# A change to a kernel

A Trainium2 kernel in raw Bass. Each change is traced through the code before it is run; then its result is given, and at the end why.

## The inputs

From the reference program:

~~~python
D_MODEL = 1024
BATCH = 1
SEQ = 256
DEPTH = 2
HEAD_DIM = 64
N_HEADS_A = 8
N_HEADS_B = 8
D_A = N_HEADS_A * HEAD_DIM
D_B = N_HEADS_B * HEAD_DIM
D_MIX = D_A + D_B
D_IN = 4 * D_A + 4 * D_B
SPLIT_POINTS = (D_A, 2 * D_A, 3 * D_A, 4 * D_A,
                4 * D_A + D_B, 4 * D_A + 2 * D_B, 4 * D_A + 3 * D_B)
DILATED_PATTERNS = ((128, 1), (512, 4), (2048, 16))
MOBA_BLOCK = 256
MOBA_TOPK = 3
MOBA_QCHUNK = 128
ROPE_THETA = 500000.0
ROPE_DIM = HEAD_DIM // 4
RMS_EPS = 1e-6
NEG_INF = -1e30
GRID_W = 64
CTX_LEN = 256
N_SUB = 3
D_FF = 2816
NA_HEADS = 8
NA_HEAD_DIM = 64
NA_KH = 8
NA_KW = 16
ML_HEADS = 4
ML_HEAD_DIM = 128
ML_CHUNK = 128
ROPE_THETA_2 = 10000.0
SG_CHUNK = 128
SG_WIDTH = 2048
SG_GROUPS = 8
NA_WIDTH = NA_HEADS * NA_HEAD_DIM
ML_WIDTH = ML_HEADS * ML_HEAD_DIM
MIX_WIDTH = NA_WIDTH + ML_WIDTH
N_GATES = 4 * ML_HEADS
P_EVEN = 3 * NA_WIDTH + 4 * ML_WIDTH + N_GATES
N_EVEN = (DEPTH + 1) // 2
N_ODD = DEPTH // 2
EPS = 1e-6
def setup_inputs(seed=0):
    out = dict(first_inputs(seed))
    for name, value in second_inputs(seed + 1).items():
        if name != "x":
            out[name + "_2"] = value
    return out
def setup_inputs(seed=0):
    import zlib
    import numpy as np
    out = dict(_drawn_inputs(seed))
    spreads = {}
    factors = {'pre_norm_gain': 3.022,
     'post_norm_gain': 3.651,
     'b_ada': 2.821,
     'b_mod_2': 2.726,
     'norm_g_2': 2.909,
     'na_rpb_2': 25.931,
     'ml_head_g_2': 22.818,
     'sg_ln_g_2': 8.0,
     'sg_ln_b_2': 41.68,
     'sg_b_s_2': 3.138}
    for name, (base, spread) in spreads.items():
        noise = np.random.default_rng([zlib.crc32(name.encode()), seed]).standard_normal(out[name].shape)
        drawn = base * np.exp(spread * noise) if base else spread * noise
        out[name] = jnp.asarray(drawn.astype(out[name].dtype))
    for name, factor in factors.items():
        out[name] = (out[name] * factor).astype(out[name].dtype)
    return out
~~~

## The kernel

This version passes the check below. Parts that the changes do not touch are left out, as marked.

~~~python
import itertools
from contextlib import ExitStack
import numpy as np
import concourse.bass as bass
from concourse import mybir
F32 = mybir.dt.float32
F32R = mybir.dt.float32r
I32 = mybir.dt.int32
ALU = mybir.AluOpType
ACT = mybir.ActivationFunctionType
AXX = mybir.AxisListType.X
D = 1024
FF = 2816
NEG = -1.0e30
CONST_COLS = dict(ident=128, ones=1, half=2, invf=8, fsel=2, acos=128, asin=128, ncm=64)
BLK_COLS = 768
MLM_COLS = 1024
def _offsets(cols):
    out, at = {}, 0
    for k, n in cols.items():
        out[k] = (at, n)
        at += n
    return out, at
CO, NCONST = _offsets(CONST_COLS)
VEC_COLS = dict(c=24, pre=16, ng=48, bs=8, gb=2)
VO, NVEC = _offsets(VEC_COLS)
def shape_constants():
    c = np.zeros((128, NCONST), np.float32)
    def put(name, a):
        o, n = CO[name]
        c[:a.shape[0], o:o + n] = a.reshape(a.shape[0], n)
    put("ident", np.eye(128, dtype=np.float32))
    put("ones", np.ones((128, 1), np.float32))
    put("half", np.full((128, 2), -0.5, np.float32))
    invf = np.power(np.float32(500000.0), -np.arange(0, 16, 2, dtype=np.float32) / np.float32(16)).astype(np.float32)
# ... lines 36 to 49 left out
    put("ncm", np.tile(np.where(inw, 0.0, 8 * NEG).astype(np.float32), (2, 1)))
# ... lines 51 to 64 left out
HALVES = [(0, 6), (6, 11)]
WHOLE = [(0, 11)]
class Queue:
    def __init__(self, sem):
        self.sem, self.n, self.items = sem, 0, []
    def op(self, fn, *after, inc=True):
        self.items.append((list(_flat(after)), fn, inc))
        if inc:
            self.n += 1
            return (self.sem, self.n)
        return None
    @property
    def last(self):
        return (self.sem, self.n)
    def run(self, eng):
        seen = {}
        for after, fn, inc in self.items:
# ... lines 82 to 91 left out
SEMS = {}
def _flat(x):
    for a in x:
        if a is None:
            continue
        if isinstance(a, tuple) and a and isinstance(a[0], str):
            yield a
        else:
            yield from _flat(a)
class Buf:
    def __init__(self, ap):
        self.ap, self.rel, self.busy = ap, [], False
class Ring:
    def __init__(self, bufs):
        self.bufs, self.i = bufs, 0
    def take(self):
        for _ in self.bufs:
            b = self.bufs[self.i % len(self.bufs)]
            self.i += 1
            if not b.busy:
                break
        assert not b.busy, "still in use"
        b.busy = True
        return b
def free(b, *tokens):
    b.rel, b.busy = list(_flat(tokens)), False
def build(nc, I, out):
    ctx = ExitStack()
    with ctx:
        SB0, SB1 = 16512, 229312
        ctx.enter_context(nc.sbuf_tensor("sb_all", [128, (SB1 - SB0) // 4], F32))
        place = [SB0]
        def sb(name, shape, dt=F32, at=None):
            n = (4 * int(np.prod(shape[1:])) + 31) // 32 * 32
            if at is None:
                at = place[0]
                place[0] += n
            assert at + n <= SB1, (name, at + n - SB1)
            return nc.alloc_sbuf_tensor_at("sb_" + name, shape, dt, offset=at)
        def sem(name):
            SEMS[name] = ctx.enter_context(nc.semaphore(name))
            return name
        SEMS.clear()
        PE, DV, AC, PO = (Queue(sem(n)) for n in ("s_pe", "s_dve", "s_act", "s_pool"))
        SP, AQ = Queue(sem("s_sp")), AC
        bank = [Buf(ctx.enter_context(nc.psum_tensor(f"bank{i}", [128, 512], F32))) for i in range(8)]
        ALLB, BA, BB = Ring(bank), Ring(bank[:4]), Ring(bank[4:])
        NSLOT = 7
        slots = []
        for i in range(NSLOT):
            s = Buf(sb(f"w{i}", [128, 2, 512]))
            s.sem, s.n = sem(f"s_w{i}"), 0
            slots.append(s)
        WR = Ring(slots)
        X = sb("X", [128, 2, D])
        XC = sb("XC", [128, 2, D])
        XN = sb("XN", [128, 2, D])
        hTh, hTl = (sb(f"hT{i}", [128, 8, 512], F32R) for i in "hl")
        hT = (hTh, hTl)
        SPL = []
        for i in range(4):
            b = Buf(None)
            b.h, b.l = (sb(f"sp{i}{x}", [128, 2, 512], F32R) for x in "hl")
            SPL.append(b)
        SPR = Ring(SPL)
        cst = sb("cst", [128, NCONST])
        vec = sb("vec", [128, NVEC])
        G = [Buf(sb(f"G{i}", [128, D])) for i in range(3)]
        acc = Ring([Buf(sb(f"acc{i}", [128, 512])) for i in range(4)])
        ball = sb("ball", [128, 512])
        PG = sb("PG", [128, D])
        SG = Ring([Buf(sb(f"sg{i}", [128, 512])) for i in range(2)])
        TM = Ring([Buf(sb(f"tm{i}", [128, 512])) for i in range(2)])
        sil = sb("sil", [128, 24])
        gbt = sb("gbt", [8, 2])
        mods = sb("mods", [128, 10, 2, 8])
        small = sb("small", [128, 160])
        posi = sb("posi", [128, 2], I32)
        sb_ssq = sb("ssq", [128, 2, 2])
        junk = sb("junk", [128, 128])
        ang, kk, rcs = (sb(x, [128, 2, 2, 8]) for x in ("ang", "kk", "rcs"))
        stats = [sb(f"stat{l}", [128, 8, 4]) for l in range(2)]
        st_, hs, nst, hr = sb("mlst", [128, 4, 24]), sb("mlhs", [128, 16]), sb("nast", [128, 8, 8]), sb("mlhr", [128, 8])
        sums = sb("sgsum", [128, 2, 8])
        arena_at = place[0]
        AW = (SB1 - arena_at) // 4
        arena = sb("arena", [128, AW])
        def C(name):
            o, n = CO[name]
            return cst[:, o:o + n]
        def V(name, a=0, b=None):
            o, n = VO[name]
            return vec[:, o + a:o + (n if b is None else b)]
        ident = C("ident")
        ones = C("ones").to_broadcast([128, 128])
        def carve(at, *dims):
            n = int(np.prod(dims))
            assert at + n <= AW, (at, n)
            v = arena[:, at:at + n]
            if len(dims) == 1:
                return v
            names = "abc"[:len(dims)]
            return v.rearrange(f"p ({' '.join(names)}) -> p {' '.join(names)}",
                               **{names[i]: dims[i] for i in range(1, len(dims))})
        more = []
        for i in range(13):
            b = Buf(sb(f"wx{i}", [128, 2, 512], at=arena_at + i * 4096))
            b.sem, b.n = sem(f"s_wx{i}"), 0
            more.append(b)
        WR.bufs = slots + more
        def load_small(q, pairs, name, *after):
            s = sem(name)
            for n, (o, i) in enumerate(pairs):
                q.op(lambda e, o=o, i=i: e.dma_start(o, i).then_inc(SEMS[s], 16), *(after if n == 0 else ()), inc=False)
            return (s, 16 * len(pairs))
        def stream(parts):
            s = WR.take()
            first = True
            for view, src in parts:
                o = view(s.ap)
                SP.op(lambda e, o=o, src=src, s=s: e.dma_start(o, src).then_inc(SEMS[s.sem], 16),
                      *(s.rel if first else ()), inc=False)
                s.n += 16
                first = False
            return s, (s.sem, s.n)
        def stream_row(w, k0, n0):
            src = w[k0 * 128:(k0 + 1) * 128, n0:n0 + 1024].rearrange("p (h n) -> p h n", h=2)
            return stream([(lambda ap: ap[:, :, :], src)])
        def plan():
            def tile(key, w, kc0, kc1, n0):
                for k0 in range(kc0, kc1, 2):
                    yield key, [(lambda ap: ap[:, :, :], w[k0 * 128:(k0 + 2) * 128, n0:n0 + 512].rearrange("(k p) n -> p k n", p=128))]
            def ffn_plan(l, f, parts):
                wi, wo = I["ffn_w_in"][l, f], I["ffn_w_out"][l, f]
                for b0, b1 in parts:
                    for s11 in range(b0, b1):
                        for k0 in range(0, 8, 2):
                            yield ("up", l, f, s11), [
                                (lambda ap, h=h: ap[:, :, h * 256:(h + 1) * 256],
                                 wi[k0 * 128:(k0 + 2) * 128, h * FF + s11 * 256:h * FF + s11 * 256 + 256]
                                 .rearrange("(k p) n -> p k n", p=128)) for h in range(2)]
                    for nh in range(2):
                        yield from tile(("down", l, f, b0, nh), wo, b0 * 2, b1 * 2, nh * 512)
# ... lines 235 to 261 left out
        LOOK, RAW = [3], 2
        def load_more():
            while len(raw) < RAW:
                t = next(todo, None)
                if t is None:
                    return
                nth[0] = nth[0] + 1 if t[0] == nth[1] else 0
                nth[1] = t[0]
                raw.append((t[0], nth[0], *stream(t[1])))
        def prime():
            load_more()
            while len(ahead) < LOOK[0] and raw and any(not b.busy for b in SPL):
                key, i, s, ld = raw.pop(0)
                u = SPR.take()
                r = s.ap[:, :, :]
                th = act(u.h[:, :, :], r, ACT.Copy, ld, u.rel)
                q = PO if at_end[0] else lo_on[0][i % len(lo_on[0])]
                tl = tt(u.l[:, :, :], r, u.h[:, :, :].bitcast(F32), ALU.subtract, th, q=q)
                free(s, tl)
                ahead.append((key, u, th, tl))
                load_more()
        def next_w(key):
            prime()
            got = ahead.pop(0)
            assert got[0] == key, (got[0], key)
            return got[1:]
        def mm(out, a, b, start, stop, *after, inc=False):
            return PE.op(lambda e: e.matmul(out, a, b, start=start, stop=stop), *after, inc=inc)
        def tr(out, a, *after, inc=False):
            p = a.shape[0]
            return PE.op(lambda e: e.transpose(out, a, ident[0:p, 0:p]), *after, inc=inc)
        def act(out, a, f, *after, **kw):
            return AC.op(lambda e: e.activation(out, a, f, **kw), *after)
        def tt(out, a, b, op, *after, q=None):
            return (q or DV).op(lambda e: e.tensor_tensor(out, a, b, op), *after)
        def ts(out, a, s1, s2, op0, op1, *after, q=None, **kw):
            if op1 is None:
                return (q or DV).op(lambda e: e.tensor_scalar(out, a, s1, None, op0, **kw), *after)
            return (q or DV).op(lambda e: e.tensor_scalar(out, a, s1, s2, op0, op1, **kw), *after)
        def stt(out, a, s, b, op0, op1, *after):
            return DV.op(lambda e: e.scalar_tensor_tensor(out=out, in0=a, scalar=s, in1=b, op0=op0, op1=op1), *after)
        def ttr(out, a, b, scale, op0, op1, accum, init, *after):
            return DV.op(lambda e: e.tensor_tensor_reduce(out=out, in0=a, in1=b, scale=scale, scalar=init,
                                                          op0=op0, op1=op1, accum_out=accum), *after)
        def cp(out, a, *after, q=None):
            q = q or DV
            if q is AC:
                return act(out, a, ACT.Copy, *after)
            return q.op(lambda e: e.tensor_copy(out, a), *after)
        turn = [0]
        def cp2(out, a, *after):
            turn[0] += 1
            return cp(out, a, *after, q=AC if turn[0] % 2 else DV)
        sm_at = [0]
        def sm(n):
            a = sm_at[0]
            sm_at[0] += n
            assert sm_at[0] <= 160, "small"
            return small[:, a:a + n]
        def rstd_of(r, ss, n, w, eps, *after):
            h = C("half")[:, 0:1].to_broadcast([128, w])
            t = ts(ss, ss, 1.0 / n, eps, ALU.mult, ALU.add, *after, q=PO)
            return tt(r, ss, h, ALU.pow, t, q=PO)
        def rstd_of_parts(r, parts, *after):
            t = stt(r, parts[:, :, 0], 1e-6, parts[:, :, 1], ALU.add, ALU.add, *after)
            return tt(r, r, C("half"), ALU.pow, t, q=PO)
        t_mem = PO.op(lambda e: e.memset(ball[:, :], 0.0))
        t_cst = load_small(SP, [(vec[:, :], I["vecs"][:, :]), (cst[:, :], I["consts"][:, :])], "s_cst")
        t_sil = act(sil[:, :], V("c"), ACT.Silu, t_cst)
        t_ball = load_small(PO, [(ball[0:48, :], I["ball"][:, :])], "s_ball", t_mem)
        rcos, rsin = rcs[:, 0, :, :], rcs[:, 1, :, :]
        def rope_tables():
            posf = sm(2)
            t = cp(posf, posi[:, :], [t_x, t_cst])
            for i in range(2):
                t = tt(ang[:, i, :, :], posf.unsqueeze(2).to_broadcast([128, 2, 8]),
                       C("invf").unsqueeze(1).to_broadcast([128, 2, 8]), ALU.mult, t)
            MAGIC = 12582912.0
            i2p = float(np.float32(1 / (2 * np.pi)))
            for i in range(2):
                t = ts(kk[:, i, :, :], ang[:, i, :, :], i2p, 0.25 * (1 - i), ALU.mult, ALU.add, t)
            t = ts(kk[:, :, :, :], kk[:, :, :, :], MAGIC, -MAGIC, ALU.add, ALU.add, t)
            c1 = 6.28125
            c2 = float(np.float32(np.round((2 * np.pi - c1) * 2 ** 20) / 2 ** 20))
            c3 = float(np.float32(2 * np.pi - c1 - c2))
            fl = lambda a: a.rearrange("p a b c -> p (a b c)")
            for cc in (c1, c2, c3):
                t = stt(fl(ang[:, :, :, :]), fl(kk[:, :, :, :]), -cc, fl(ang[:, :, :, :]), ALU.mult, ALU.add, t)
            t = ts(ang[:, 0, :, :], ang[:, 0, :, :], float(np.float32(np.pi / 2)), None, ALU.add, None, t)
            pi = float(np.nextafter(np.float32(np.pi), np.float32(0)))
            t = ts(fl(ang[:, :, :, :]), fl(ang[:, :, :, :]), pi, -pi, ALU.min, ALU.max, t)
            return act(fl(rcs[:, :, :, :]), fl(ang[:, :, :, :]), ACT.Sin, t)
        M = {}
        owed = []
        def mod_reduce(accs, tks, nh, targets, ring):
            todo = []
            for x, (ci, name, kind, extra) in enumerate(targets):
                a, tk = accs[x], tks[x]
                p = ring.take()
                if kind == "gate":
                    te = mm(p.ap[:, :], ones, a.ap[:, :], True, True, tk, p.rel, inc=True)
                else:
                    for c4 in range(4):
                        te = tr(p.ap[:, c4 * 128:(c4 + 1) * 128], a.ap[:, c4 * 128:(c4 + 1) * 128], tk, p.rel, inc=c4 == 3)
                free(a, te)
                todo.append((p, te, name, kind, extra))
            def evacuate():
                for p, te, name, kind, extra in todo:
                    if kind == "gate":
                        g, dep, mul = extra
                        o = g.ap[:, nh * 512:(nh + 1) * 512]
                        if mul is None:
                            tv = act(o, p.ap[:, :], ACT.Copy, te, g.rel, scale=dep)
                        else:
                            tv = tt(o, p.ap[:, :], mul[:, nh * 512:(nh + 1) * 512], ALU.mult, te, g.rel, dep)
                        free(p, tv)
                    else:
                        idx, gain = extra
                        o = mods[:, idx, 0 if kind == "shift" else 1, nh * 4:nh * 4 + 4]
                        i = p.ap[:, :].rearrange("p (c q) -> p c q", c=4)
                        tv = DV.op(lambda e, o=o, i=i: e.reduce_sum(o, i, axis=AXX), te)
                        free(p, tv)
                        if kind == "scale":
                            tv = stt(o, o, 1.0, gain[:, nh * 4:nh * 4 + 4], ALU.add, ALU.mult, tv)
                    M.setdefault(name, []).append(tv)
            return evacuate
        def settle(n=100):
            while owed and n:
                mod_reduce(*owed.pop(0), BB if any(not b.busy for b in BB.bufs) else BA)()
                n -= 1
        def vectors():
            out_ = []
            for l in range(2):
                n = f"a{l}"
                for i, t in enumerate(((0, n + "sh", "shift", (l, None)),
                                       (0, n + "sc", "scale", (l, V("pre", l * 8, l * 8 + 8))),
                                       (0, n + "gt", "gate", (G[l], "post", PG)))):
                    out_.append((I["w_ada"][l], i * 1024, l * 6 + i * 2, [t]))
            gi = {(0, 0): 2, (0, 1): 1, (0, 2): 2, (1, 0): 0, (1, 1): 1, (1, 2): 2}
            for l in range(2):
                for j in range(3):
# ... lines 403 to 405 left out
                    tg = [[(1, n + "sh", "shift", (2 + l * 3 + j, None))], [(1, n + "sc", "scale", (2 + l * 3 + j, gain))],
                          [(1, n + "gt", "gate", (G[gi[l, j]], half, None))]]
                    if l == 0 and j < 2:
                        tg[0].append((2, n + "xsh", "shift", (8 + j, None)))
                        tg[1].append((2, n + "xsc", "scale", (8 + j, gain)))
                    if l == 0 and j == 0:
                        tg[2].append((2, n + "xgt", "gate", (G[0], half, None)))
                    for i in range(3):
                        out_.append((I["w_mod"][l], (3 * j + i) * 1024, 12 + l * 18 + (3 * j + i) * 2, tg[i]))
            return out_[:5] + out_[6:8] + out_[5:6] + out_[8:]
        VECTORS = vectors()
        loads = ((w, k0, n0) for w, n0, _, _ in VECTORS[2:] for k0 in range(8))
        loaded = []
        def load_ahead(depth):
            while len(loaded) < depth:
                t = next(loads, None)
                if t is None:
                    return
                loaded.append(stream_row(*t))
        def first_loads():
            for nh in range(2):
                for k0 in range(0, 8, 2):
                    for w, n0, _, _ in VECTORS[:2]:
                        src = w[k0 * 128:(k0 + 2) * 128, n0 + nh * 512:n0 + nh * 512 + 512]
                        yield stream([(lambda ap: ap[:, :, :], src.rearrange("(k p) n -> p k n", p=128))])
        first = first_loads()
        def first_half(nh, got):
            accs, tks = [acc.take() for _ in range(2)], []
            for v in range(2):
                row = VECTORS[v][2] + nh
                tks.append(ts(accs[v].ap[:, :], ball[:, :], ident[:, row:row + 1], None, ALU.mult, None, accs[v].rel, t_ball,
                              t_cst))
            for k0 in range(0, 8, 2):
                tiles = [got.pop(0) for _ in range(2)]
                for k in range(2):
                    for v in range(2):
                        s, ld = tiles[v]
                        sc = sil[:, k0 + k:k0 + k + 1]
                        o = accs[v].ap[:, :]
                        tks[v] = stt(o, s.ap[:, k, :], sc, o, ALU.mult, ALU.add, ld, t_sil, tks[v])
                        if k == 1:
                            free(s, tks[v])
                yield
            for v in range(2):
                owed.append(([accs[v]], [tks[v]], nh, VECTORS[v][3]))
        def mod_all():
            for w, n0, row, targets in VECTORS[2:]:
                while any(t[2] == "gate" and t[3][0].busy for t in targets):
                    yield "wait"
                for x, t in enumerate(targets):
                    if t[2] == "gate":
                        t[3][0].busy = True
                        if t[3][1] == "post":
                            l = row // 6
                            assert l == 0 or "a0gt" in M
                            tp = load_small(AQ, [(PG[:, :], I["post_norm_gain"][l:l + 1, :].partition_broadcast(128))],
                                            f"s_pg{l}", M.get("a0gt"))
                            targets[x] = (*t[:3], (t[3][0], tp, PG))
                while sum(not b.busy for b in acc.bufs) < 2 * len(targets):
                    settle(1)
                accs, tks = {}, {}
                for nh in range(2):
                    for x in range(len(targets)):
                        a = accs[nh, x] = acc.take()
                        tks[nh, x] = ts(a.ap[:, :], ball[:, :], ident[:, row + nh:row + nh + 1], None, ALU.mult, None,
                                        a.rel, t_ball, t_cst)
                for k in range(8):
                    load_ahead(3)
                    s, ld = loaded.pop(0)
                    for x, (ci, *_) in enumerate(targets):
                        for nh in range(2):
                            o = accs[nh, x].ap[:, :]
                            sc = sil[:, ci * 8 + k:ci * 8 + k + 1]
                            tks[nh, x] = stt(o, s.ap[:, nh, :], sc, o, ALU.mult, ALU.add, ld, t_sil, tks[nh, x])
                            if nh == 1 and x == len(targets) - 1:
                                free(s, list(tks.values()))
                            yield
                for nh in range(2):
                    owed.append(([accs[nh, x] for x in range(len(targets))], [tks[nh, x] for x in range(len(targets))],
                                 nh, targets))
                if len(targets) == 2:
                    for _ in range(4):
                        yield
            settle()
            yield
        filler = mod_all()
        rate, credit = [0.0], [0.0]
        def tick(n=1):
            credit[0] += rate[0] * n
            while credit[0] >= 1:
                credit[0] -= 1
                next(filler, None)
        def pump(n):
            for _ in range(n):
                next(filler, None)
        def need(name):
            while len(M.get(name, ())) < 2:
                if any(name == t[1] for o in owed for t in o[3]):
                    settle(1)
                else:
                    assert next(filler, None) != "wait"
            return M[name]
        R = {"hT": [], "XN": [], "arena": [], "ssq": []}
        ssq = sb_ssq
        def square(src, j, nh, dep, q):
            c = slice(nh * 512, (nh + 1) * 512)
            o, i, a = XN[:, j, c], src[:, j, c], ssq[:, j, nh:nh + 1]
            if q is AC:
                return act(o, i, ACT.Square, dep, R["XN"], R["ssq"], accum_out=a, scale=1 / 32)
            return ttr(o, i, i, 1 / 1024, ALU.mult, ALU.add, a, 0.0, dep, R["XN"], R["ssq"])
        def norm_hT(*a, **kw):
            return drive(norm_steps(*a, **kw))
        def norm_steps(src, dep, idx, names, col0, squares=None, res=None):
# ... lines 519 to 534 left out
            if col0 == 0 and groups_ == 1:
                at_end[0] = True
                prime()
                at_end[0] = False
# ... lines 539 to 544 left out
            for group in groups:
# ... lines 546 to 559 left out
                for c2, p, t_ in banks:
                    b = SG.take()
                    tv = []
                    for h in range(2):
# ... lines 564 to 568 left out
                        else:
                            tv.append(act(o, i, ACT.Identity, t_, tsh, tsc, b.rel, scale=sc, bias=sh))
                    free(p, tv)
                    if c2 == 0:
                        t12 = []
                        for h in range(2):
                            o = b.ap[:, h * 256:h * 256 + 256]
                            c = (slice(None), h, slice(col0, col0 + 256))
                            t1 = cp(hTh[c], o, tv[h], R["hT"])
                            t12.append([t1, tt(hTl[c], o, hTh[c].bitcast(F32), ALU.subtract, t1, R["hT"])])
                        free(b, t12)
                        res += t12
# ... lines 581 to 585 left out
                    t1 = cp(hTh[c], tb, tv, R["hT"], q=AC if c2 % 2 else DV)
                    t2 = tt(hTl[c], tb, hTh[c].bitcast(F32), ALU.subtract, t1, R["hT"], q=PO if c2 % 2 else DV)
                    free(b, t1, t2)
                    res += [[t1, t2]] * 2
# ... lines 590 to 592 left out
        def transpose_tok(dst, src, nch, dep, rel, ring):
            res = []
            for c2 in range(nch // 2):
                p = ring.take()
                for h in range(2):
                    for j in range(2):
                        t_ = tr(p.ap[:, h * 256 + j * 128:h * 256 + j * 128 + 128],
                                src[:, j, (c2 * 2 + h) * 128:(c2 * 2 + h + 1) * 128], dep, p.rel, inc=h == 1 and j == 1)
                tv = cp2(dst[:, c2 * 2:c2 * 2 + 2, 0:256], p.ap[:, :].rearrange("p (a b) -> p a b", a=2), t_, rel)
                free(p, tv)
                res.append(tv)
            return res, t_
        def transpose_parts(dst, src, nch, dep, rel, ring):
            res = []
            for c2 in range(nch // 2):
# ... lines 608 to 613 left out
                pb = p.ap[:, :].rearrange("p (a b) -> p a b", a=2)
                t1 = act(dst[0][c], pb, ACT.Copy, t_, rel)
                t2 = tt(dst[1][c], pb, dst[0][c].bitcast(F32), ALU.subtract, t1, rel)
                free(p, t2)
                res += [[t1, t2]] * 2
            return res, t_
        def tok_unit(key, parts, kc0, at, banks, cols, dep, first, last, toks):
            u = next_w(key)
            tok_pair(u, parts, at, banks, cols, range(len(cols)), dep, first, last, toks)
            free(u[0], toks)
        def tok_pair(u, parts, at, banks, cols, which, dep, first, last, toks):
            u, wh, wl = u
            ah, al = parts
            for x in which:
                for k in range(2):
                    kc, fi = at + k, first and k == 0
                    o, c = banks[x].ap[:, :], slice(cols[x], cols[x] + 128)
                    mm(o, ah[:, kc, c], u.h[:, k, :], fi, False, wh, dep[kc], banks[x].rel if fi else None)
                    mm(o, ah[:, kc, c], u.l[:, k, :], False, False, wl)
                    toks[x] = mm(o, al[:, kc, c], u.h[:, k, :], False, last and k == 1, inc=k == 1)
        deferred = []
        def flush():
            while deferred:
                deferred.pop(0)()
# ... lines 638 to 651 left out
        def gemm_out(name, halves, ring, half_done=None):
            banks = [[ring.take() for _ in range(2)] for _ in range(2)]
            toks = [[None, None], [None, None]]
            for i, (kc0, parts, dep) in enumerate(halves):
                for nh in range(2):
                    for k0 in (0, 2):
# ... lines 658 to 668 left out
        def drive(gen, others=()):
            others = list(others)
            while True:
                try:
                    next(gen)
                except StopIteration as e:
                    return e.value
                for o in others:
                    next(o, None)
        def rest(gen):
            for _ in gen:
                pass
        def pairs_of(gen):
            for _ in gen:
                next(gen, None)
                yield
        def rope_half(tq, dep):
            v = tq.rearrange("p j (h d) -> p j h d", d=64)
            t1, t2 = v[:, :, :, 0:8], v[:, :, :, 8:16]
            co = rcos.unsqueeze(2).to_broadcast([128, 2, 8, 8])
            si = rsin.unsqueeze(2).to_broadcast([128, 2, 8, 8])
            b = TM.take()
            w = [b.ap[:, i * 128:(i + 1) * 128].rearrange("p (j h d) -> p j h d", j=2, h=8) for i in range(4)]
# ... lines 692 to 694 left out
            td = tt(w[3], t1, si, ALU.mult, dep)
            te = tt(t1, w[0], w[1], ALU.subtract, ta, tb, td)
            tf = tt(t2, w[2], w[3], ALU.add, tc_, td)
            free(b, te, tf)
            return [te, tf]
        def block1(l, xdep, sq=None):
            n = f"a{l}"
            if l == 0:
                th = []
                steps = norm_steps(X, xdep, l, n, 0, sq, th)
                start(steps)
                assert not any(b.busy for b in more)
                R["arena"] = [b.rel for b in more]
            else:
                th = norm_hT(X, xdep, l, n, 0, sq)
            a0 = R["arena"]
            blk = carve(0, 2, 384)
            tq = [Buf(carve(768 + i * 1024, 2, 512)) for i in range(2)]
            for b in tq:
                b.rel = list(_flat([a0]))
            TQ = Ring(tq)
# ... lines 716 to 722 left out
            PB = Ring([Buf(carve(o + i * 384, 384)) for i in range(3)])
            PT = Ring([Buf(carve(o + 1152 + i * 384, 384)) for i in range(3)])
# ... lines 725 to 727 left out
            T = {}
            def project(kind, g, ring=BA):
                banks, toks = yield from gemm_tok(ring, ("b1", l, kind, g), hT, (0, 128), 8, th)
                R["hT"] = [toks[1]]
                if kind in "qk":
# ... lines 733 to 738 left out
                    def post():
                        res, tl = transpose_tok(qT[g] if kind == "q" else kT[g], b.ap, 4, [tr2, tc], a0, BB)
                        free(b, tl)
                        T[kind, g] = res
                    deferred.append(post)
                else:
                    dst = vv[g] if kind == "v" else sg[g]
                    T[kind, g] = [act(dst[:, j, :], banks[j].ap[:, :], ACT.Copy if kind == "v" else ACT.Silu, toks[j], a0)
                                  for j in range(2)]
                    for j in range(2):
                        free(banks[j], T[kind, g][j])
                yield
            def attention(g):
                st = {}
                for i in range(8 + 3):
                    if i < 8:
                        h, pr, po = i, i // 2, 64 * (i % 2)
                        S = BB.take()
                        q, k = qT[g], kT[g]
                        mm(S.ap[:, 0:128], q[po:po + 64, pr, 0:128], k[po:po + 64, pr, 0:128], True, True,
                           T["q", g], T["k", g], S.rel)
                        T["s", g] = t_ = mm(S.ap[:, 128:384], q[po:po + 64, pr, 128:256], k[po:po + 64, pr, :], True, True, inc=True)
                        b = PB.take()
                        m, r = stat[:, i, 0:2], stat[:, i, 2:4]
# ... lines 763 to 766 left out
                        free(S, ta, tb)
                        ta = act(b.ap[:, 0:128], b.ap[:, 0:128], ACT.Exp, ta, scale=-1.0, bias=m[:, 0:1],
                                 accum_out=r[:, 0:1])
                        tb = act(b.ap[:, 128:384], b.ap[:, 128:384], ACT.Exp, tb, scale=-1.0, bias=m[:, 1:2],
# ... lines 771 to 806 left out
            def gated(g):
                c = slice(g * 512, (g + 1) * 512)
                return [tt(y[:, j, c], y[:, j, c], sg[g][:, j, :], ALU.mult, T["y", g], T["g", g][j]) for j in range(2)]
            def finish(g, ty):
                tyT[g], tl = transpose_parts(yT[g], y[:, :, g * 512:(g + 1) * 512], 4, ty, T["s", g], BB)
                R["XN"] = [tl]
# ... lines 813 to 836 left out
            AB = itertools.chain(A, Bt)
# ... lines 838 to 849 left out
            def half_done(nh, banks, toks):
                for j in range(2):
                    b = (SG if nh else TM).take()
                    tb4.append(b)
                    tsq.append(act(b.ap[:, :], banks[j].ap[:, :], ACT.Square, toks[j], b.rel,
                                   accum_out=ss[:, j * 2 + nh:j * 2 + nh + 1], scale=1 / 32))
                    tg[j, nh] = tt(b.ap[:, :], banks[j].ap[:, :], G[l].ap[:, nh * 512:(nh + 1) * 512], ALU.mult, tsq[-1],
                                   gt, b.rel)
                    free(banks[j], tg[j, nh])
            O = gemm_out(("b1o", l), [(0, yT[0], lambda: tyT[0]), (4, yT[1], lambda: tyT[1])], BA, half_done)
# ... lines 860 to 885 left out
        def context_norm():
            T_ctx.append((yield from norm_steps(XC, [t_xc, t_xc], 8, "m00x", 256)))
        def residuals(dst, banks, toks, nh, g, gdep, xdep, res, squares=True):
            c = slice(nh * 512, (nh + 1) * 512)
            tm, ta, sq = [TM.take(), TM.take()], [], []
# ... lines 891 to 973 left out
                def add(x, nh, banks, toks):
                    dst, _, _, _, g = streams[x]
                    sq.extend(residuals(dst, banks[2 * x:2 * x + 2], toks[2 * x:2 * x + 2], nh, g, tgt[x], [res[x], th],
                                        res[x], x == 0 and b1 == 11))
# ... lines 978 to 991 left out
                    def context_tail():
                        for i, u in enumerate(kept):
                            tok_pair(u, (gTh, gTl), 2 + 2 * i, banks, cols, (2, 3), tg, False, 4 + 2 * i == nch, toks)
                            free(u[0], toks)
                            prime()
                        add(1, nh, banks, toks)
                        R["arena"] = [PE.last]
                        free(streams[1][4], res[1])
                        return res[1]
# ... lines 1001 to 1004 left out
        def mixer_small():
            return carve(12288, 8, 16), carve(12800, 512)
        def even_mixer(xdep, sq):
# ... lines 1008 to 1014 left out
            def context_norm():
                for a, b in zip(thx, (yield from norm_steps(XC, cdep, 9, "m01x", 256))):
                    th.append([a, b])
# ... lines 1018 to 1020 left out
            def area(*dims):
                v = carve(at[0], *dims)
                at[0] += int(np.prod(dims))
                return v
# ... lines 1025 to 1032 left out
            U = Ring(SG.bufs + [Buf(PG[:, i * 512:(i + 1) * 512]) for i in range(2)])
            PT = TM
# ... lines 1035 to 1038 left out
            TQ = Ring([Buf(xcf[:, 0:1024].rearrange("p (a b) -> p a b", a=2))])
            y = XN
            T = {}
# ... lines 1042 to 1091 left out
                        def post(jj=jj, bv=bv, tc=tc, b=b):
                            res, tl = transpose_tok(dst[:, :, jj * 128:jj * 128 + 256], bv, 4, tc, a0, BB)
                            free(b, tl)
                            T[kind] += res
# ... lines 1096 to 1123 left out
            def scan(o, init, lo, back, dep):
                sl = slice(lo, lo + 256)
                f = (lambda ap: ap[:, sl][:, ::-1]) if back else (lambda ap: ap[:, sl])
                return DV.op(lambda e: e.tensor_tensor_scan(f(o), f(r_a), f(r_f), init, ALU.mult, ALU.add), dep)
# ... lines 1128 to 1144 left out
            def mlstm(h):
                S = [BB.take() for _ in range(2)]
# ... lines 1147 to 1173 left out
                fc = fcol.rearrange("p (j r) -> p r j", j=2)[:, 2 * h:2 * h + 2, :]
                te = [act(us[c].ap[:, :], us[c].ap[:, :], ACT.Exp, tn, bias=nm[:, c:c + 1]) for c in range(4)]
                t_ = tt(fl_.rearrange("p (d j) -> p d j", d=2), nm.rearrange("p (d j) -> p d j", d=2), fc, ALU.subtract, tn,
                        T["F"])
                tfl = act(fl_, fl_, ACT.Exp, t_)
                yield
                tp = []
                for c in range(4):
                    tp.append(ttr(us[c].ap[:, :], us[c].ap[:, :], S[c % 2].ap[:, :], float(np.float32(128 ** -0.5)),
                                  ALU.mult, ALU.add, den[:, c:c + 1], 0.0, te[c], s_))
                for j in range(2):
                    free(S[j], tp[j], tp[2 + j])
# ... lines 1186 to 1190 left out
                for j in range(2):
                    ta = act(us[j].ap[:, :], us[j].ap[:, :], ACT.Copy, t_, scale=rn[:, j:j + 1])
                    ta = stt(us[j].ap[:, :], us[2 + j].ap[:, :], rn[:, 2 + j:3 + j], us[j].ap[:, :], ALU.mult, ALU.add, ta)
                    free(us[2 + j], ta)
# ... lines 1195 to 1207 left out
                pv = BB.take()
                for j, (pt, tb) in enumerate(pts):
                    for x in range(4):
                        tb = mm(pv.ap[:, j * 128:(j + 1) * 128], pt.ap[:, x * 128:(x + 1) * 128],
                                mv[:, x, h * 128:(h + 1) * 128], x == 0, x == 3, tb, T["mv"], pv.rel, inc=x == 3)
                    free(pt, tb)
                yc = 512 + h * 128
                tc = []
                for j in range(2):
                    tc.append(cp(y[:, j, yc:yc + 128], pv.ap[:, j * 128:(j + 1) * 128], tb, R["XN"]))
                    tq_ = act(junk[:, :], y[:, j, yc:yc + 128], ACT.Square, tc[-1], AC.last,
                              accum_out=hs[:, j * 4 + h:j * 4 + h + 1])
                    tc.append(tq_)
# ... lines 1221 to 1223 left out
            def nattn():
                st = {}
                NU = Ring([Buf(carve(11776, 512)), Buf(carve(12288, 512))])
                NP = Ring([Buf(xcf[:, i * 512:(i + 1) * 512]) for i in range(2)])
# ... lines 1228 to 1231 left out
                def bias_load(h):
                    return load_small(SP, [(nb[h % 2].ap[ph * 64:ph * 64 + 64, :],
                                            I["na_rpb"][:, h, (1 - ph) * 64:(7 - ph) * 64]) for ph in range(2)],
                                      f"s_nb{h}", nb[h % 2].rel, cdep)
                def bias_scaled(h, t_):
                    b = nb[h % 2].ap.rearrange("p (a c) -> p a c", a=6)
                    return stt(b, b, 8.0, C("ncm").unsqueeze(1).to_broadcast([128, 6, 64]), ALU.mult, ALU.add, t_)
                tnext = bias_load(0)
                for i in range(18):
                    if i < 16:
                        h, j = i // 2, i % 2
                        pr, po = h // 2, 64 * (h % 2)
                        S = BB.take()
                        T["s", 0] = t_ = mm(S.ap[:, :], nqT[po:po + 64, pr, j * 128:(j + 1) * 128], nkT[po:po + 64, pr, :], True, True,
                                T["nq"], T["nk"], S.rel, inc=True)
                        if j == 0:
                            tnb = bias_scaled(h, tnext)
# ... lines 1249 to 1259 left out
                        ta = tt(q[:, 2:3], q[:, 0:1], q[:, 1:2], ALU.min, ta, tb)
                        ta = act(u.ap[:, :], u.ap[:, :], ACT.Exp, ta, tb, scale=-1.0, bias=q[:, 2:3], accum_out=q[:, 3:4])
                        st[i] = (u, q, ta)
                    if 1 <= i <= 16:
# ... lines 1264 to 1273 left out
                    if i >= 2:
# ... lines 1275 to 1277 left out
                        for x in range(4):
                            t_ = mm(p.ap[:, 0:64], pt.ap[:, x * 128:(x + 1) * 128], nv[:, x, h * 64:h * 64 + 64], x == 0,
                                    x == 3, tv, T["nv"], p.rel, inc=x == 3)
                        free(pt, t_)
# ... lines 1282 to 1284 left out
                    yield
            yT = [[sb(f"mxT{g}{x}", [128, 4, 256], F32R, at=arena_at + 4 * (g * 5120 + i * 1024))
                   for i, x in enumerate("hl")] for g in range(2)]
            tyT = {}
            def finish(g, ty):
                tyT[g], tl = transpose_parts(yT[g], y[:, :, g * 512:(g + 1) * 512], 4, ty, T["s", g], BB)
                R["XN"] = [tl]
# ... lines 1292 to 1336 left out
            def half_done(nh, banks, toks):
                sq.extend(residuals(X, banks, toks, nh, G[1], gt, [xdep, th], res))
            O = gemm_out(("mxo",), [(4, yT[1], lambda: tyT[1]), (0, yT[0], lambda: tyT[0])], BA, half_done)
            for _ in range(3):
# ... lines 1341 to 1345 left out
            for _ in range(4):
                next(O, None)
            rate[0] = 0
            drive(O)
            R["hT"] = [PE.last]
# ... lines 1351 to 1354 left out
        def spatial(xdep, sq):
            th = norm_hT(X, xdep, 6, "m11", 0, sq)
            a0 = R["arena"]
            uv = carve(0, 4, 2048)
            u, v = uv[:, 0:2, :], uv[:, 2:4, :]
            lg, lb = carve(8192, 2048), carve(10240, 2048)
            ws = carve(12288, 8, 128)
            umT = [sb(f"umT{x}", [128, 16, 256], F32R, at=arena_at + 4 * (4096 + i * 4096)) for i, x in enumerate("hl")]
            T = {}
            def project(n4, dst, acc_, others=()):
                banks, toks = drive(gemm_tok(BA, ("sg", n4), hT, (0, 128), 8, th), others)
                for j in range(2):
                    o = dst[:, j, (n4 % 4) * 512:(n4 % 4 + 1) * 512]
                    kw = dict(accum_out=sums[:, j, n4 % 4:n4 % 4 + 1]) if acc_ else {}
                    t_ = act(o, banks[j].ap[:, :], ACT.Gelu_apprx_tanh, toks[j], a0, **kw)
                    free(banks[j], t_)
                    T.setdefault(("v" if acc_ else "u", j), []).append(t_)
                R["hT"] = [toks[1]]
            project(4, v, True)
            tl = load_small(SP, [(ws, I["sg_w_s"]), (lg, I["sg_ln_g"].partition_broadcast(128)),
                                 (lb, I["sg_ln_b"].partition_broadcast(128))], "s_sg", a0)
            for n4 in range(5, 8):
                project(n4, v, True)
            tv = []
            def layer_norm():
# ... lines 1380 to 1385 left out
                for j in range(2):
                    q = sums[:, j, :]
                    t_ = act(xn_flat, v[:, j, :], ACT.Square, tm, R["XN"], bias=q[:, 5:6], accum_out=q[:, 6:7])
                    R["XN"] = [t_]
                    tr_.append(rstd_of(q[:, 7:8], q[:, 6:7], 2048, 1, 1e-6, t_))
# ... lines 1391 to 1404 left out
            for g in range(8):
                p = BB.take()
                c = slice(g * 256, g * 256 + 256)
                for j in range(2):
                    t_ = mm(p.ap[:, j * 256:j * 256 + 256], ws[:, g, :], v[:, j, c], True, True, tv, tl, p.rel, inc=j == 1)
                tj = []
                for j in range(2):
# ... lines 1412 to 1418 left out
            for nh in range(2):
                banks, toks = drive(gemm_tok(BA, ("sgo", nh), umT, (0, 128), 16, tT, 4 if nh else 0))
                sq += residuals(X, banks, toks, nh, G[1], gt, [xdep, th], res)
            free(G[1], res)
            R["arena"] = [PE.last, DV.last, AC.last]
            return res, sq
        xn_flat = XN[:, :, :].rearrange("p a b -> p (a b)")
        got = [next(first) for _ in range(3)]
        t_x = load_small(SP, [(X[:, :, :], I["x"].rearrange("(j p) d -> p j d", p=128)),
                              (posi[:, :], I["positions"][:, :]), (gbt[:, :], I["gbt"][:, :])], "s_x")
        got += [next(first) for _ in range(5)]
        load_more()
        got += list(first)
        WR.bufs = slots
        t_xc, t_rope = [], []
        def start(steps):
            half = first_half(0, got)
            next(half)
            next(half)
            next(steps)
            next(half)
            next(steps)
            next(steps)
            rest(half)
            settle()
            LOOK[0] = 2
            prime()
            next(steps)
            rest(first_half(1, got))
            LOOK[0] = 3
            lo_on[0] = [PO, PO, DV]
        def start_rest(steps):
            settle()
            rest(steps)
        xd, sq = [t_x, t_x], [square(X, j, nh, t_x, AC) for j in range(2) for nh in range(2)]
        for l in range(2):
            rate[0] = 2.0
            xd, sq = block1(l, xd, sq)
            lo_on[0] = [PO, DV]
        rate[0] = 1.4
        gw_, hg_ = mixer_small()
        t_gw = load_small(SP, [(gw_, I["mix_w_in"][:, 3584:3600].rearrange("(k p) n -> p k n", p=128)),
                               (hg_, I["ml_head_g"].partition_broadcast(128))], "s_gw", R["arena"])
        xd, sq = ffn(0, 0, "m00", [(X, xd, 2, "", G[2]), (XC, [t_xc, t_xc], 8, "x", G[0])], sq)
        rate[0] = 0.5
        xd, sq = even_mixer(xd, sq)
        rate[0] = 1.0
        tfg = load_small(SP, [(PG[:, :], I["final_g"].partition_broadcast(128))], "s_fg", R["arena"])
        xd, sq = ffn(0, 1, "m02", [(X, xd, 4, "", G[2])], sq)
        xd, sq = ffn(1, 0, "m10", [(X, xd, 5, "", G[0])], sq)
        xd, sq = spatial(xd, sq)
        xd, sq = ffn(1, 1, "m12", [(X, xd, 7, "", G[2])], sq)
        rest(filler)
        r = sm(2)
        t_ = rstd_of_parts(r, ssq, sq)
        s_out = sem("s_out")
        for j in range(2):
            tj = stt(XN[:, j, :], X[:, j, :], r[:, j:j + 1], PG[:, :], ALU.mult, ALU.mult, t_, tfg, sq)
            SP.op(lambda e, j=j: e.dma_start(out[j * 128:(j + 1) * 128, :], XN[:, j, :]).then_inc(SEMS[s_out], 16), tj,
                  inc=False)
        SP.op(lambda e: e.wait_ge(SEMS[s_out], 32), inc=False)
        block = ctx.enter_context(nc.Block())
        block.sync(SP.run)
        block.tensor(PE.run)
        block.vector(DV.run)
        block.scalar(AC.run)
        block.gpsimd(PO.run)
def kernel(**a):
    import concourse.bacc as bacc
    from concourse.bass_utils import run_bass_kernel_spmd
    a = {k: np.asarray(v) for k, v in a.items()}
    cols = lambda v: v.reshape(-1, 128).T
    vecs = np.zeros((128, NVEC), np.float32)
    def put(name, v):
        o, n = VO[name]
        vecs[:, o:o + n] = v
    put("c", np.concatenate([cols(a["c"]), cols(a["c_2"]), cols(a["c_ctx_2"])], axis=1))
    put("pre", cols(a["pre_norm_gain"]))
    put("ng", cols(a["norm_g_2"]))
    put("bs", a["sg_b_s_2"][0].T)
# ... lines 1499 to 1512 left out
    for k, v in arrays.items():
        v = np.ascontiguousarray(v)
        feed["in_" + k] = v
        ins[k] = nc.dram_tensor("in_" + k, v.shape, mybir.dt.from_np(v.dtype), kind="ExternalInput").ap()
    out = nc.dram_tensor("out_x", (256, D), F32, kind="ExternalOutput").ap()
# ... lines 1518 to 1521 left out
~~~

## The check

Each version is built for the chip and then run in the instruction-level simulator with its race detector on. The run must end, and the outputs must be finite and agree with the reference within bounds. A version can fail by a data race, a semaphore race, a deadlock, NaN or inf, wrong values, a read of memory that it has not written, or a refusal by the build. The simulator fills memory that was never written with NaN and refuses most reads of bytes that still belong to an earlier tile.

## Change 1, to the kernel above

~~~diff
--- before.py
+++ after.py
@@ -156,8 +156,14 @@
         SPR = Ring(SPL)
         cst = sb("cst", [128, NCONST])
         vec = sb("vec", [128, NVEC])
-        G = [Buf(sb(f"G{i}", [128, D])) for i in range(3)]
-        acc = Ring([Buf(sb(f"acc{i}", [128, 512])) for i in range(4)])
+        def both(name, n):
+            at = place[0]
+            b = Buf(sb(name, [128, n]))
+            b.r = sb(name + "r", [128, n], F32R, at=at)
+            return b
+        G = [both(f"G{i}", D) for i in range(3)]
+        acc = Ring([both(f"acc{i}", 512) for i in range(4)])
+        ones_r = sb("ones_r", [128, 1], F32R)
         ball = sb("ball", [128, 512])
         PG = sb("PG", [128, D])
         SG = Ring([Buf(sb(f"sg{i}", [128, 512])) for i in range(2)])
@@ -183,7 +189,6 @@
             o, n = VO[name]
             return vec[:, o + a:o + (n if b is None else b)]
         ident = C("ident")
-        ones = C("ones").to_broadcast([128, 128])
         def carve(at, *dims):
             n = int(np.prod(dims))
             assert at + n <= AW, (at, n)
@@ -328,6 +333,7 @@
         t_mem = PO.op(lambda e: e.memset(ball[:, :], 0.0))
         t_cst = load_small(SP, [(vec[:, :], I["vecs"][:, :]), (cst[:, :], I["consts"][:, :])], "s_cst")
         t_sil = act(sil[:, :], V("c"), ACT.Silu, t_cst)
+        t_one = act(ones_r[:, :], C("ones"), ACT.Copy, t_cst)
         t_ball = load_small(PO, [(ball[0:48, :], I["ball"][:, :])], "s_ball", t_mem)
         rcos, rsin = rcs[:, 0, :, :], rcs[:, 1, :, :]
         def rope_tables():
@@ -359,7 +365,8 @@
                 a, tk = accs[x], tks[x]
                 p = ring.take()
                 if kind == "gate":
-                    te = mm(p.ap[:, :], ones, a.ap[:, :], True, True, tk, p.rel, inc=True)
+                    mm(p.ap[:, :], ones_r[:, :].to_broadcast([128, 128]), extra[0].r[:, nh * 512:(nh + 1) * 512], True, False, tk, t_one, p.rel)
+                    te = mm(p.ap[:, :], ones_r[:, :].to_broadcast([128, 128]), a.r[:, :], False, True, inc=True)
                 else:
                     for c4 in range(4):
                         te = tr(p.ap[:, c4 * 128:(c4 + 1) * 128], a.ap[:, c4 * 128:(c4 + 1) * 128], tk, p.rel, inc=c4 == 3)
@@ -480,6 +487,15 @@
                             if nh == 1 and x == len(targets) - 1:
                                 free(s, list(tks.values()))
                             yield
+                gates = [(x, t[3][0], nh) for x, t in enumerate(targets) if t[2] == "gate" for nh in range(2)]
+                th = {}
+                for x, g, nh in gates:
+                    th[nh, x] = act(g.r[:, nh * 512:(nh + 1) * 512], accs[nh, x].ap[:, :], ACT.Copy, tks[nh, x], g.rel)
+                if gates:
+                    yield
+                for x, g, nh in gates:
+                    a = accs[nh, x]
+                    tks[nh, x] = tt(a.r[:, :], a.ap[:, :], g.ap[:, nh * 512:(nh + 1) * 512], ALU.subtract, th[nh, x])
                 for nh in range(2):
                     owed.append(([accs[nh, x] for x in range(len(targets))], [tks[nh, x] for x in range(len(targets))],
                                  nh, targets))
@@ -1452,7 +1468,7 @@
             rest(steps)
         xd, sq = [t_x, t_x], [square(X, j, nh, t_x, AC) for j in range(2) for nh in range(2)]
         for l in range(2):
-            rate[0] = 2.0
+            rate[0] = 1.8
             xd, sq = block1(l, xd, sq)
             lo_on[0] = [PO, DV]
         rate[0] = 1.4
@@ -1462,7 +1478,7 @@
         xd, sq = ffn(0, 0, "m00", [(X, xd, 2, "", G[2]), (XC, [t_xc, t_xc], 8, "x", G[0])], sq)
         rate[0] = 0.5
         xd, sq = even_mixer(xd, sq)
-        rate[0] = 1.0
+        rate[0] = 1.15
         tfg = load_small(SP, [(PG[:, :], I["final_g"].partition_broadcast(128))], "s_fg", R["arena"])
         xd, sq = ffn(0, 1, "m02", [(X, xd, 4, "", G[2])], sq)
         xd, sq = ffn(1, 0, "m10", [(X, xd, 5, "", G[0])], sq)
~~~

### Trace

1. The diff, hunk by hunk.
- Hunk 1: `both` gives each of `G0..G2` ([128,1024]) and `acc0..acc3` ([128,512]) a second tensor `b.r` of type F32R at the same offset; new tile `ones_r` [128,1] F32R.
- Hunk 2: the F32 broadcast `ones` is removed.
- Hunk 3: `t_one` copies `C("ones")` into `ones_r` on ScalarE after `t_cst`; one more increment of `s_act`.
- Hunk 4: the gate matmul becomes two F32R matmuls into one bank, reading `G.r` and `a.r`.
- Hunk 5: in `mod_all`, a ScalarE copy of each accumulator into `g.r`, a yield, then a VectorE subtract into `a.r`; `tks` is replaced.
- Hunks 6 and 7: `rate[0]` 2.0 to 1.8 and 1.0 to 1.15.

2. Space. `both` reads `at = place[0]` before the first `sb`, and the second `sb` has `at` given, so `place` does not move twice. `ones_r` takes 32 bytes, and `AW` shrinks by 8 words. Bytes before the arena: slots 28672, X/XC/XN 24576, hT 32768, SPL 32768, cst 461×4 → 1856, vec 98×4 → 416, G 12288, acc 8192, ball 2048, PG 4096, SG and TM 8192, small tiles 96+32+640+640+32+32+512+384+256+384+64+256+32+64 = 3424. Sum 159296; 229312 − 16512 − 159296 = 53504 bytes, AW = 13376. With `ones_r`: 53472 bytes, AW = 13368. Printed demands: `wx12` ends at 13×4096 = 53248 bytes; `carve(12800, 512)` and `carve(12288, 8, 128)` end at word 13312. Both fit, with 56 words spare. The `area` calls of `even_mixer` are left out.

3. Is `ones` still named anywhere? Among printed lines only the replaced matmul used it; `gate_sums` is left out. `ones_r` is written under its own name by `t_one`, and the first matmul lists `t_one` among its waits.

4. Writes into `g.r`. First gate: `VECTORS[2]`, `a0gt`, `G[0]`, `rel` empty. `th[0,0]` writes `G0r[:, 0:512]` after `tks[0,0]`, `th[1,0]` writes `[512:1024]` after `tks[1,0]`. Those tokens are the last `stt` of k = 7, so the sums are complete. For a reused G, the loop `while any(... t[3][0].busy ...)` yields "wait" until `free` has set `g.rel`, and the copy waits on `g.rel`. With the order m00gt (G2, G0), m01gt (G1), m02gt (G2), each G is released before its new copy; the earlier readers are covered by that token.

5. The subtract: writes `a.r`, reads `a.ap` and `g.ap`, waits `th`. `th` completed after the last VectorE `stt` on `a`, so the read of `a.ap` on VectorE is ordered through ScalarE, and ScalarE's own read of `a.ap` ends before the overwrite. Both SBUF inputs start at partition 0. The write is in place, element for element.

6. Matmuls. The first waits `tk` (now the subtract, hence after `th`), `t_one`, `p.rel`, with `start=True`; the second has `start=False`, same bank, all 512 columns and 128 partitions, so it adds. It carries no wait, but the Trainium skill, "TensorE: Matmul & The Clock Gate", states that matmuls start and end in program order, so the first one's wait on `tk` covers `a.r`, and `te` covers both reads. `free(a, te)` protects the accumulator's next use. The evacuation into `g.ap[:, nh half]` waits `te`, after the matmul's read of that half of `g.r`. Half 1 of G still holds the high part while half 0 is evacuated; the columns are disjoint, and `need` returns only with two tokens.

7. Values: high + (a − high), summed over partitions with weight 1.0, gives the old column sums up to the rounding of the low part. With two targets, `gates` has four entries, `th` keys (0,0),(1,0),(0,1),(1,1), and the two G differ (G2, G0).

8. Names. The subtract reads `g.ap` ("sb_G0") whose bytes were last written as "sb_G0r". For `a0gt` nothing has written "sb_G0" before: its only printed writer is `evacuate`, which comes later. Elsewhere the kernel reads an F32R tile as F32 through `hTh[c].bitcast(F32)`, under one name. Does a read under the other name count as another tile's bytes? The kernel already overlaps names: `wx{i}`, `mxT`, `umT` lie over `arena`, and all lie over `sb_all`. In those printed cases each name is written before it is read (`wx` by DMA, `mxT` by `transpose_parts`, arena views by their producers). Here the order is new: write as `G0r`, first read as `G0` with no write as `G0` between. The simulator refuses most reads of bytes that still belong to an earlier tile, and these bytes belong to `G0r`. The subtract also reads `a.ap` while writing `a.r`; afterwards only `a.r` is read until the next `ts` rewrites `a.ap`, which is consistent.

9. Operand legality for the build. Each accumulator's bytes are now consumed as F32R by a matmul, while F32 instructions (`ts`, `stt`) also write the same bytes, under a different name; G likewise is written as F32 by `evacuate`. The direct producers of `g.r`, `a.r` and `ones_r` all write F32R. The stationary operand is an F32R column with step 0 over 128 columns; the old one was F32. The Trainium skill does not say whether a step-0 F32R stationary operand is accepted. This stays an open risk and would be met before the run.

10. Rates. Hunk 7 speeds the filler. `a1gt` loads PG after `M.get("a0gt")`, guarded by the assert; vector order puts a1sh and a1sc, m00sh and m00sc between, and the `settle(1)` for free accumulators reduces `a0gt` first. `tfg` overwrites PG after `R["arena"]`, long after the `a1gt` evacuation that block 1 of layer 1 needs. At rate 1.15 the filler may reach a busy G early, where it only yields "wait". At 1.8 `need` pulls the filler forward as required. The extra yield comes before `owed.append`, so no reduce is traced ahead of the subtract. All tokens are made before their waits are traced, so no cycle forms.

11. Weighing. Ordering closes at steps 4 to 6, values at step 7, space at step 2. Two matters remain: the build's treatment of the F32R broadcast operand (step 9), possible but unsupported by any stated rule, and the read of `g.ap` over bytes last written as `g.r` (step 8), which happens on every schedule at the first gate `a0gt`. All these tiles are placed by hand over `sb_all`, so ownership tracking by name may be looser for them, which leaves a pass open. The forecast is a refused read of another tile's bytes at the subtract in `mod_all`.

Verdict before the run: it reads memory that it has not written, or goes out of bounds (chance of passing: 40 in 100).

### Result

The version read memory that it had not written, or went out of bounds.

~~~text
RuntimeError: Attempt to read data for sbuf tensor sb_G0_71 (id: 29) accessed memory that's potentially conflicting with
  - sb_G0r_72 (line 130, 
~~~

## Trying a fix

Step 8 found this: `sb_G0_71` (id 29) is the subtract's `g.ap`, and `sb_G0r_72`, to which line 130 belongs before the message is cut, is the `g.r` that ScalarE wrote. The read must use the writer's name, bitcast as `hTh` is.

~~~diff
--- before.py
+++ after.py
@@ -496,5 +496,5 @@
                 for x, g, nh in gates:
                     a = accs[nh, x]
-                    tks[nh, x] = tt(a.r[:, :], a.ap[:, :], g.ap[:, nh * 512:(nh + 1) * 512], ALU.subtract, th[nh, x])
+                    tks[nh, x] = tt(a.r[:, :], a.ap[:, :], g.r[:, nh * 512:(nh + 1) * 512].bitcast(F32), ALU.subtract, th[nh, x])
                 for nh in range(2):
                     owed.append(([accs[nh, x] for x in range(len(targets))], [tks[nh, x] for x in range(len(targets))],
~~~

The subtract now reads the bytes under the name that wrote them, with the same wait and values. Elsewhere `a.ap` is rewritten by `ts` before its next read, and `g.ap` by `evacuate`. No space or semaphore count changes. The remaining risk is a tracker that rejects the in-place `a.ap` to `a.r` pair or the half-by-half renaming of `G`, or a later fault that the first one hid. A pass is likely. Chance of passing: 83 in 100.

The patched version passed the check.

The run bears out that the subtract's read was the refused one, and that the in-place `a.ap` to `a.r` pair and the half-by-half renaming of `G` pass; the patched version was not run on a chip. The patch only quiets the check: bytes, arithmetic and waits stay as they were. It gives up no overlap and no part of the change, and the printed code shows no second read to mend.

## Why change 1 failed

The rule comes from the message and the check: the simulator refuses most reads of bytes that still belong to another tile, whatever waits order them. Before the change each `G` and each accumulator had one name.

By the code, only the checker objects: both names share one offset and shape, and the subtract waits on `th[nh, x]`, so a chip would read the bytes just written (not run).

The trace in hindsight. Step 8 decided it. The sums of step 2 recount to 159296 bytes without `ones_r`, and to AW = 13368 with it.

Step 9's doubt, the step-0 F32R stationary operand, is settled for the build and the simulator: the failing version got past the build, and the patched version keeps that operand and passes. Step 11's guess that hand-placed tiles may be tracked more loosely is refuted by the message.

Left-out lines carried step 3 (any other use of `ones`; the name `gate_sums` that it cites appears in no printed line), step 4's release of each G, step 8's arena views, and step 10's claim that `R["arena"]` orders `tfg` after the `a1gt` evacuation.

To carry over. When a change declares a second tensor name over the same SBUF bytes to get another dtype, check for each read which name last wrote those bytes. The simulator refuses most reads under the other name even when a semaphore orders them, while `.bitcast` on the writer's name is accepted.
